# A change to a kernel

A Trainium2 kernel in Tile. Each change is traced through the code before it is run; then its result is given, and at the end why.

## The inputs

From the reference program:

~~~python
D_MODEL = 1024
BATCH = 1
SEQ = 512
DEPTH = 1
CHUNK = 64
ROPE_THETA = 10000.0
RMS_EPS = 1e-6
NEG_INF = -1e30
A_HEADS = 8
A_HEAD_DIM = 64
A_WIDTH = A_HEADS * A_HEAD_DIM
IDX_HEADS = 8
IDX_DIM = 64
IDX_ROPE_DIM = 32
TOPK_MAX = 256
SPARSE_Q_BLOCK = 32
B_HEADS = 8
B_NOPE_DIM = 64
B_ROPE_DIM = 32
B_QK_DIM = B_NOPE_DIM + B_ROPE_DIM
B_V_DIM = 64
B_WIDTH = B_HEADS * B_V_DIM
Q_LORA = 384
KV_LORA = 256
DENSE_Q_BLOCK = 128
D_MIX = A_WIDTH + B_WIDTH
IN_SPLITS = (A_WIDTH, A_WIDTH, A_WIDTH, A_WIDTH, IDX_HEADS * IDX_DIM, IDX_DIM, IDX_HEADS,
             Q_LORA, KV_LORA, B_ROPE_DIM, B_WIDTH)
D_IN = 4 * A_WIDTH + IDX_HEADS * IDX_DIM + IDX_DIM + IDX_HEADS + Q_LORA + KV_LORA + B_ROPE_DIM + B_WIDTH
kernel_name = "hybrid_dsa_mla_parallel_heads"
_drawn_inputs = setup_inputs
def setup_inputs(seed: int = 0) -> dict:
    key = jax.random.key(seed)
    ks = jax.random.split(key, 12)
    f32 = jnp.float32
    def gain(k, n):
        return 1.0 + 0.02 * jax.random.normal(k, (DEPTH, n), f32)
    x = jax.random.normal(ks[0], (BATCH, SEQ, D_MODEL), f32)
    norm_gain = gain(ks[1], D_MODEL)
    w_in = jax.random.normal(ks[2], (DEPTH, D_MODEL, D_IN), f32) * D_MODEL ** -0.5
    a_q_norm = gain(ks[3], A_HEAD_DIM)
    a_k_norm = gain(ks[4], A_HEAD_DIM)
    b_q_latent_norm = gain(ks[5], Q_LORA)
    b_kv_latent_norm = gain(ks[6], KV_LORA)
    w_uq = jax.random.normal(ks[7], (DEPTH, Q_LORA, B_HEADS * B_QK_DIM), f32) * Q_LORA ** -0.5
    w_ukv = jax.random.normal(ks[8], (DEPTH, KV_LORA, B_HEADS * (B_NOPE_DIM + B_V_DIM)), f32) * KV_LORA ** -0.5
    b_q_norm = gain(ks[9], B_QK_DIM)
    b_k_norm = gain(ks[10], B_QK_DIM)
    w_out = jax.random.normal(ks[11], (DEPTH, D_MIX, D_MODEL), f32) * D_MIX ** -0.5
    return {"x": x, "norm_gain": norm_gain, "w_in": w_in, "a_q_norm": a_q_norm,
            "a_k_norm": a_k_norm, "b_q_latent_norm": b_q_latent_norm,
            "b_kv_latent_norm": b_kv_latent_norm, "w_uq": w_uq, "w_ukv": w_ukv,
            "b_q_norm": b_q_norm, "b_k_norm": b_k_norm, "w_out": w_out}
def setup_inputs(seed=0):
    import zlib
    import numpy as np
    out = dict(_drawn_inputs(seed))
    spreads = {}
    factors = {'norm_gain': 6.317,
     'a_q_norm': 8.0,
     'a_k_norm': 8.0,
     'b_q_latent_norm': 8.0,
     'b_kv_latent_norm': 8.0,
     'b_q_norm': 8.0,
     'b_k_norm': 8.0}
    for name, (base, spread) in spreads.items():
        noise = np.random.default_rng([zlib.crc32(name.encode()), seed]).standard_normal(out[name].shape)
        drawn = base * np.exp(spread * noise) if base else spread * noise
        out[name] = __import__('jax').numpy.asarray(drawn.astype(out[name].dtype))
    for name, factor in factors.items():
        out[name] = (out[name] * factor).astype(out[name].dtype)
    return out
~~~

## The kernel

This version passes the check below.

~~~python
from contextlib import ExitStack
import numpy as np
import concourse.bass as bass
import concourse.tile as tile
from concourse import mybir
from concourse._compat import with_exitstack
F32 = mybir.dt.float32
F32R = mybir.dt.float32r
AF = mybir.ActivationFunctionType
OP = mybir.AluOpType
AX = mybir.AxisListType
S = 512
D = 1024
NT = S // 128
EPS = 1e-6
NEG = -1e30
TOPK = 128
COL = {"q_a": 0, "k_a": 512, "v_a": 1024, "g_a": 1536, "q_i": 2048, "k_i": 2560,
       "c_q": 2632, "c_kv": 3016, "k_rope": 3272, "g_b": 3304}
def constants():
    pos = np.arange(S, dtype=np.float32)
    def table(d):
        half = d // 2
        freqs = np.power(10000.0, -np.arange(half) * 2.0 / d).astype(np.float32)
        ang = (pos[:, None] * freqs[None, :]).astype(np.float64)
        c, s = np.cos(ang), np.sin(ang)
        t = np.stack([np.concatenate([c, c], 1), np.concatenate([-s, s], 1)], 1)
        return t.reshape(NT, 128, 2, d).transpose(1, 2, 0, 3).reshape(128, -1).astype(np.float32)
    q = np.arange(128)
    mask = np.where((q[None, :] // 64) <= (q[:, None] // 64), 0.0, NEG).astype(np.float32)
    wide = np.concatenate([np.zeros((128, 384), np.float32), mask], 1)
    return np.ascontiguousarray(
        np.concatenate([table(64), table(32), np.eye(128, dtype=np.float32), wide], 1))
@with_exitstack
def layer(ctx: ExitStack, tc: tile.TileContext, x, norm_gain, w_in, a_q_norm, a_k_norm, b_q_latent,
          b_kv_latent, w_uq, w_ukv, b_q_norm, b_k_norm, w_out, cst, out):
    nc = tc.nc
    P = ctx.enter_context(tc.tile_pool(name="sb", bufs=1))
    PS = ctx.enter_context(tc.tile_pool(name="ps", bufs=1, space=bass.MemoryType.PSUM))
    ctx.enter_context(tc.manual_schedule(engines={mybir.EngineType.PE}))
    BUFS = {"tmp": 5, "sml": 24, "b8": 4, "qk8": 4, "V": 2, "gm": 11, "bk": 4, "bq": 4, "pt2": 4, "pt1": 4, "wst": 3, "wh": 9,
            "wl": 9, "z0": 2, "z1": 2, "z2": 2, "z3": 2, "m8": 4}
    def sb(tag, shape, dt=F32, name=None):
        return P.tile(list(shape), dt, name=name or tag, tag=tag, bufs=BUFS[tag])
    def tmp(shape=(128, 512)):
        return sb("tmp", shape)
    def small(n):
        return sb("sml", (128, n))
    BANKS = {"mm": 3, "tr": 2, "sc": 2, "pv": 1}
    def psum(tag):
        return PS.tile([128, 512], F32, name=tag, tag=tag, bufs=BANKS[tag])
    def f32(ap):
        return ap.bitcast(F32)
    def rows(ap, n):
        return bass.AP(tensor=ap.tensor, offset=ap.offset, ap=[[0, 128], [1, n]])
    def tok(t):
        return slice(t * 128, t * 128 + 128)
    clock = [0.0]
    waiting = []
    def matmul(o, l, r, start, stop):
        nc.tensor.matmul(o, l, r, start=start, stop=stop)
        clock[0] += max(r.shape[-1], 128) * 0.417
    def transpose(o, i, idn):
        nc.tensor.transpose(o, i, idn)
        clock[0] += 107.0
    def later(ns, fn):
        waiting.append((clock[0] + ns, len(waiting), fn))
    def tick():
        while True:
            due = [w for w in waiting if w[0] <= clock[0]]
            if not due:
                return
            w = min(due, key=lambda e: e[:2])
            waiting.remove(w)
            w[2]()
    def settle():
        while waiting:
            w = min(waiting, key=lambda e: e[:2])
            waiting.remove(w)
            w[2]()
    def run(g):
        for _ in g:
            tick()
    def take(g, n):
        for _ in range(n):
            if next(g, None) is None:
                return
            yield 1
    def weave(*streams):
        live = [[g, n, 0] for g, n in streams]
        while live:
            s = min(live, key=lambda e: e[2] / e[1])
            if next(s[0], None) is None:
                live.remove(s)
            s[2] += 1
            tick()
    def low(g, offset):
        while True:
            with tc.high_priority(offset=-offset):
                if next(g, None) is None:
                    return
            yield 1
    def mm3(o, lh, ll, rh, rl, first, last):
        matmul(o, lh, rh, first, False)
        matmul(o, lh, rl, False, False)
        matmul(o, ll, rh, False, last)
    def mm2(o, l, rh, rl, first, last):
        matmul(o, l, rh, first, False)
        matmul(o, l, rl, False, last)
    xv = x.rearrange("(t p) d -> p t d", p=128)
    xin = [sb("qk8", (128, 2, D), name=f"xin{i}") for i in range(2)]
    ident = P.tile([128, 128], F32, name="ident")
    grow = tmp((16, 128))
    for t in range(NT):
        nc.sync.dma_start(xin[t // 2][:, t % 2], xv[:, t])
        if t == 1:
            nc.sync.dma_start(ident, cst[:, 768:896])
            nc.sync.dma_start(grow[0:8], norm_gain.rearrange("(k p) -> k p", p=128))
            nc.sync.dma_start(grow[8:11], b_q_latent.rearrange("(k p) -> k p", p=128))
            nc.sync.dma_start(grow[11:13], b_kv_latent.rearrange("(k p) -> k p", p=128))
    nhalf = P.tile([128, 8], F32, name="nhalf")
    nc.gpsimd.memset(nhalf, -0.5)
    ones = P.tile([128, 1], F32, name="ones")
    nc.gpsimd.memset(ones, 1.0)
    def rsqrt(dst, src):
        nc.gpsimd.tensor_tensor(dst, src, nhalf[:, :src.shape[-1]], op=OP.pow)
    AHEAD = 9
    A0 = 1
    X3 = 4
    X4 = 2
    IB = ("sc",)
    KT = (5, 3, 5, 6)
    I0, I1, I2 = 10, 6, 18
    SK = (1, 0, 0, 0, 1, 0)
    copies, used = [], [0]
    def first(ins, m=3):
        for c in copies[used[0] + 1 + m:]:
            tc.add_manual_dep(c.ins, ins.ins.name, mybir.DependencyInfo(
                mybir.DependencyClass.NoSync, mybir.DependencyReason.DATA), reason="order")
    NB, NK, LQ = 15, 6, 10000
    plan, where, done = [], {}, []
    IN = {"q_a": 0, "k_a": 512, "v_a": 1024, "g_a": 1536, "q_i": 2048, "g_b": 3304}
    def weight(name, eng="P"):
        part = None
        if "/" in name:
            name, part = name.split("/")
        if name in IN:
            w, k0, k1, c, n = w_in, 0, 8, IN[name], 512
        elif name == "c_q":
            w, k0, k1, c, n = w_in, 0, 8, 2632, 384
        elif name == "c_kv":
            w, k0, k1, c, n = w_in, 0, 8, 3016, 256
        elif name[:3] == "ukv":
            w, k0, k1, c, n = w_ukv, 0, 2, 512 * int(name[3]), 512
        elif name[:2] == "uq":
            w, k0, k1, c, n = w_uq, 0, 3, 384 * int(name[2]), 384
        else:
            k0, k1 = {"ob": (4, 8), "oa": (0, 3), "oz": (3, 4)}[name[:2]]
            w, c, n = w_out, 512 * int(name[2]), 512
        ks = list(range(k0, k1))
        if part:
            a, b = part.split(":")
            ks = ks[int(a):int(b)]
        for i, k in enumerate(ks):
            where[name, k - k0] = len(plan)
            plan.append((w, k, c, n, eng[i % len(eng)]))
    def chunk(w, k, c, n, eng):
        st = sb("wst", (128, n))
        nc.sync.dma_start(st, w[k * 128:(k + 1) * 128, c:c + n])
        h = sb("wh", (128, n), F32R)
        l = sb("wl", (128, n), F32R)
        copies.append(nc.scalar.copy(h, st))
        (nc.gpsimd if eng == "P" else nc.vector).tensor_tensor(l, st, f32(h), op=OP.subtract)
        return h, l
    def wt(name, i):
        j = where[name, i]
        used[0] = max(used[0], j)
        while len(done) < min(len(plan), j + AHEAD):
            done.append(chunk(*plan[len(done)]))
        return done[j]
    weight("q_i", "P")
    weight("c_kv", "P")
    weight("c_q", "P")
    for n in ("g_b/0:2", "ukv0", "g_b/2:3", "uq0", "g_b/3:5", "ukv1", "g_b/5:6", "uq1", "g_b/6:8"):
        weight(n, "PPD")
    for n in ("g_a", "q_a", "k_a", "v_a", "ob0", "ob1", "oa0", "oa1", "oz0", "oz1"):
        weight(n)
    def tok_jobs(name, nk, lh, ll, n, tiles, use):
        def job(t):
            def step(a, k):
                h, l = wt(name, k)
                mm3(a[:, :n], lh(k)[:, tok(t)], ll(k)[:, tok(t)], h[:, :n], l[:, :n], k == 0, k == nk - 1)
            return nk, step, lambda a: use(t, a)
        return [job(t) for t in tiles]
    def feat_jobs(name, nk, rh, rl, tiles, use):
        def job(c, m):
            def step(a, k):
                h, l = name(k) if callable(name) else wt(name, k)
                mm3(a[:m], h[:, c:c + m], l[:, c:c + m], rh(k), rl(k), k == 0, k == nk - 1)
            return nk, step, lambda a: use((c, m), a)
        return [job(c, m) for c, m in tiles]
    def stream(jobs, group=2, banks=("mm",), skew=True):
        order, start = [], 0
        for i, (nk, _, _) in enumerate(jobs):
            s = start if skew else start - start % nk
            order += [(s + k, i, k) for k in range(nk)]
            start += nk / group
        acc = {}
        for _, i, k in sorted(order):
            nk, step, use = jobs[i]
            if k == 0:
                acc[i] = psum(banks[i % len(banks)])
            step(acc[i], k)
            if k == nk - 1:
                use(acc.pop(i))
            yield 1
    wst = sb("qk8", (128, 8, 104), name="smw")
    wv = w_in.rearrange("(k p) c -> p k c", p=128)
    nc.sync.dma_start(wst[:, :, 0:32], wv[:, :, 3272:3304])
    nc.sync.dma_start(wst[:, :, 32:104], wv[:, :, 2560:2632])
    SWH, SWL = sb("V", (128, 8, 104), F32R, "swh"), sb("V", (128, 8, 104), F32R, "swl")
    gains = P.tile([128, 13], F32, name="gains")
    XH = [sb("b8", (128, 4, S), F32R, f"xh{i}") for i in range(2)]
    XL = [sb("b8", (128, 4, S), F32R, f"xl{i}") for i in range(2)]
    def xh(k):
        return XH[k // 4][:, k % 4]
    def xl(k):
        return XL[k // 4][:, k % 4]
    for t in range(NT):
        xt = xin[t // 2][:, t % 2]
        r = small(4)
        sq = tmp(), tmp()
        nc.scalar.activation(sq[0], xt[:, 0:512], AF.Square, accum_out=r[:, 0:1])
        nc.vector.tensor_tensor_reduce(sq[1], xt[:, 512:], xt[:, 512:], 1.0, 0.0, OP.mult, OP.add, r[:, 1:2])
        nc.vector.tensor_tensor(r[:, 2:3], r[:, 0:1], r[:, 1:2], op=OP.add)
        nc.vector.tensor_scalar(r[:, 2:3], r[:, 2:3], 1.0 / D, EPS, op0=OP.mult, op1=OP.add)
        rsqrt(r[:, 3:4], r[:, 2:3])
        nc.vector.tensor_scalar(xt, xt, r[:, 3:4], None, op0=OP.mult)
    nc.scalar.copy(SWH, wst)
    nc.gpsimd.tensor_tensor(SWL, wst, f32(SWH), op=OP.subtract)
    gp = psum("pv")
    transpose(gp[:, :13], grow[:13], ident[:13, :13])
    nc.scalar.copy(gains, gp[:, :13])
    xb = {}
    def x_turn(t):
        hf = t // 2
        if t % 2 == 0:
            xb[hf] = [psum(b) for b in (("mm", "tr", "sc", "tr"), ("sc", "mm", "mm", "pv"))[hf]]
        for k in range(8):
            c = (k % 2) * 256 + (t % 2) * 128
            transpose(xb[hf][k // 2][:, c:c + 128], xin[hf][:, t % 2, k * 128:k * 128 + 128], ident)
        for k in range(8 if t % 2 else 0):
            p = xb[hf][k // 2][:, (k % 2) * 256:(k % 2) * 256 + 256]
            h, l = [f(k)[:, hf * 256:hf * 256 + 256] for f in (xh, xl)]
            nc.scalar.activation(h, p, AF.Copy, scale=gains[:, k:k + 1])
            nc.vector.scalar_tensor_tensor(l, p, gains[:, k:k + 1], f32(h), op0=OP.mult, op1=OP.subtract)
    cs32 = P.tile([128, 2, NT, 32], F32, name="cs32")
    nc.sync.dma_start(cs32, cst[:, 512:768])
    wide = P.tile([128, 512], F32, name="wide")
    nc.sync.dma_start(wide, cst[:, 896:1408])
    gb = P.tile([128, 2, 96], F32, name="gb")
    nc.sync.dma_start(gb[:, 0], rows(b_q_norm, 96))
    nc.sync.dma_start(gb[:, 1], rows(b_k_norm, 96))
    ga = P.tile([128, 2, 64], F32, name="ga")
    nc.sync.dma_start(ga[:, 0], rows(a_q_norm, 64))
    nc.sync.dma_start(ga[:, 1], rows(a_k_norm, 64))
    def table(dst, raw, g, d):
        h = d // 2
        nc.gpsimd.tensor_tensor(dst[:, 0], raw[:, 0], g[:, None, :].to_broadcast([128, NT, d]), op=OP.mult)
        for a, b in ((0, h), (h, 0)):
            nc.gpsimd.tensor_tensor(dst[:, 1, :, a:a + h], raw[:, 1, :, a:a + h],
                                    g[:, None, b:b + h].to_broadcast([128, NT, h]), op=OP.mult)
    TB = [P.tile([128, 2, NT, 32], F32, name=f"tb{i}") for i in range(2)]
    TA = [P.tile([128, 2, NT, 64], F32, name=f"ta{i}") for i in range(2)]
    gqk = P.tile([128, 64], F32, name="gqk")
    def tables():
        raw = tmp((128, 2, NT, 64))
        nc.sync.dma_start(raw, cst[:, 0:512])
        for i in range(2):
            table(TB[i], cs32, gb[:, i, 64:96], 32)
        nc.gpsimd.tensor_tensor(gqk, gb[:, 0, 0:64], gb[:, 1, 0:64], op=OP.mult)
        for i in range(2):
            table(TA[i], raw, ga[:, i], 64)
    def halves(ap):
        return ap.rearrange("p h (s d) -> p h s d", s=2)
    def rope_mul(m1, m2, src, tab, t, heads, d):
        h = d // 2
        nc.vector.tensor_tensor(
            halves(m2), halves(src)[:, :, ::-1, :],
            tab[:, 1, t].rearrange("p (s d) -> p s d", s=2)[:, None].to_broadcast([128, heads, 2, h]), op=OP.mult)
        nc.vector.tensor_tensor(m1, src, tab[:, 0, t][:, None, :].to_broadcast([128, heads, d]), op=OP.mult)
    def split(h, l, p):
        nc.scalar.copy(h, p)
        return nc.vector.tensor_tensor(l, p, f32(h), op=OP.subtract)
    sm = P.tile([128, NT, 104], F32, name="sm")
    KIH = sb("z3", (128, S), F32R, "kih")
    KIL = sb("z3", (128, S), F32R, "kil")
    def use_small(_, a):
        st = tmp()
        nc.scalar.copy(st[:104], a[:104])
        def turn():
            p = psum("tr")
            for t in range(NT):
                transpose(p[:, t * 104:t * 104 + 104], st[:104, tok(t)], ident[:104, :104])
            nc.scalar.copy(sm.rearrange("p t c -> p (t c)"), p[:, :416])
            kid = tmp((128, NT, 128))
            k4 = kid.rearrange("p t (u d) -> p t u d", u=2)
            m = tmp((128, 2, NT, 32))
            src = sm[:, :, 32:64]
            nc.vector.tensor_tensor(m[:, 0], src, cs32[:, 0], op=OP.mult)
            nc.vector.tensor_tensor(halves(m[:, 1]), halves(src)[:, :, ::-1, :], halves(cs32[:, 1]), op=OP.mult)
            for u in range(2):
                nc.vector.tensor_tensor(k4[:, :, u, 0:32], m[:, 0], m[:, 1], op=OP.add)
                nc.vector.tensor_copy(k4[:, :, u, 32:64], sm[:, :, 64:96])
            def turn2():
                p = psum("tr")
                for t in range(NT):
                    transpose(p[:, tok(t)], kid[:, t], ident)
                split(KIH, KIL, p)
            later(3500, turn2)
        later(1500, turn)
    cq, ckv, cqs, ckvs = [], [], [], []
    def latent(a, gcol, hl, sqs, tag):
        h = sb(tag, (128, S), F32R, "lath")
        l = sb(tag, (128, S), F32R, "latl")
        sq = tmp()
        g = gains[:, gcol + len(hl):gcol + len(hl) + 1]
        nc.scalar.activation(sq, a, AF.Square)
        nc.scalar.activation(h, a, AF.Copy, scale=g)
        nc.vector.scalar_tensor_tensor(l, a, g, f32(h), op0=OP.mult, op1=OP.subtract)
        if sqs:
            nc.gpsimd.tensor_tensor(sqs[0], sqs[0], sq, op=OP.add)
        else:
            sqs.append(sq)
        hl.append((h, l))
    def lat_q(_, a):
        latent(a, 8, cq, cqs, "gm")
    def lat_kv(_, a):
        latent(a, 11, ckv, ckvs, "pt2")
    for t in (0, 1, 2):
        x_turn(t)
    sm_acc = psum("mm")
    def small_step(hf, k):
        c = slice(hf * 256, hf * 256 + 256)
        mm3(sm_acc[:104, c], SWH[:, k], SWL[:, k], xh(k)[:, c], xl(k)[:, c], k == 0, k == 7)
    for k in range(8):
        small_step(0, k)
        if k == X3:
            x_turn(3)
    HALF = slice(0, 64), slice(64, 128)
    QI = [sb("qk8", (128, 4, 384), F32R, f"qi{u}") for u in range(2)]
    def use_qi(t, a):
        q = tmp()
        q3 = q.rearrange("p (h d) -> p h d", h=8)
        m = tmp((128, 8, 32))
        first(nc.scalar.copy(q, a))
        rope_mul(q3[:, :, 0:32], m, q3[:, :, 0:32], cs32, t, 8, 32)
        nc.gpsimd.tensor_tensor(q3[:, :, 0:32], q3[:, :, 0:32], m, op=OP.add)
        def turn():
            p = psum("tr")
            for h in range(4):
                transpose(p[:, tok(h)], q[:, tok(h)], ident)
            p3 = p.rearrange("p (h c) -> p h c", h=4)
            for u in range(2):
                a, b = QI[u][HALF[u], :, tok(t - 1)], QI[u][HALF[1 - u], :, tok(t - 1)]
                split(a, b, p3[HALF[u]])
        later(3500, turn)
    qi_ = stream(tok_jobs("q_i", 8, xh, xl, 512, [1, 2, 3], use_qi), 3, skew=True)
    run(take(qi_, X4))
    for k in range(8):
        small_step(1, k)
        run(take(qi_, 1))
    use_small(None, sm_acc)
    run(qi_)
    tables()
    dve = [None]
    masks = {0: wide[:, 384:512]}
    ACC = {t: P.tile([128, (t + 1) * 128], F32, name=f"acc{t}") for t in (1, 2, 3)}
    def index():
        for t in (3, 2, 1):
            n = (t + 1) * 128
            acc = masks[t] = ACC[t]
            for h in range(8):
                u = h % 2
                p = psum(IB[h % len(IB)])
                matmul(p[:, :n], QI[u][:, h // 2, tok(t - 1)], KIH[:, :n], True, False)
                matmul(p[:, :n], QI[u][HALF[u], h // 2, tok(t - 1)], KIL[HALF[u], :n], False, True)
                r = tmp()
                nc.scalar.activation(r[:, :n], p[:, :n], AF.Relu)
                w = sm[:, t, 96 + h:97 + h]
                if h == 0:
                    nc.vector.tensor_scalar(acc, r[:, :n], w, None, op0=OP.mult)
                else:
                    nc.vector.scalar_tensor_tensor(acc, r[:, :n], w, acc, op0=OP.mult, op1=OP.add)
                yield 1
            dve[0] = nc.vector.scalar_tensor_tensor(acc, acc, 512 ** -0.5, wide[:, 512 - n:], op0=OP.mult, op1=OP.add).ins
    def topk():
        for _ in range(TOPK // 8):
            for t in (3, 2, 1):
                with tc.issue_after(dve[0]):
                    m = sb("m8", (128, 8))
                    nc.vector.max(m, masks[t])
                    dve[0] = nc.vector.match_replace(masks[t], m, masks[t], -3e38).ins
                yield 1
        for t in (1, 2, 3):
            nc.vector.tensor_scalar(masks[t], masks[t], -2e38, NEG, op0=OP.is_gt, op1=OP.mult)
    ix = index()
    lkv = stream(feat_jobs("c_kv", 8, xh, xl, [(0, 128), (128, 128)], lat_kv), 2, ("pv", "mm"), SK[1])
    lq = stream(feat_jobs("c_q", 8, xh, xl, [(0, 128), (128, 128), (256, 128)], lat_q), 3, skew=SK[2])
    run(take(lkv, I0))
    weave((lkv, 16 - I0), (take(ix, I1), I1))
    weave((take(lq, I2), I2), (ix, 24 - I1))
    tk = topk()
    rl = P.tile([128, 8], F32, name="rl")
    rl2 = P.tile([128, 8], F32, name="rl2")
    kr = P.tile([128, NT, 32], F32, name="kr")
    kb = P.tile([128, NT], F32, name="kb")
    def latent_scales():
        pss = psum("mm")
        for i, s in enumerate((cqs[0], ckvs[0])):
            for t in range(NT):
                nc.tensor.matmul(pss[:, 4 * i + t:4 * i + t + 1], s[:, tok(t)], ones, start=True, stop=True)
        t8 = small(8)
        nc.vector.tensor_scalar(t8[:, 0:4], pss[:, 0:4], 1.0 / 384, EPS, op0=OP.mult, op1=OP.add)
        nc.vector.tensor_scalar(t8[:, 4:8], pss[:, 4:8], 1.0 / 256, EPS, op0=OP.mult, op1=OP.add)
        rsqrt(rl, t8)
        nc.vector.scalar_tensor_tensor(rl2, rl, 1.0 / 96, rl, op0=OP.mult, op1=OP.mult)
    weave((lq, 24 - I2), (take(tk, KT[0]), KT[0]))
    gA, gB = [], []
    def gate_jobs(name, res):
        def use(_, a):
            g = sb("gm", (128, S), name="gate")
            nc.scalar.activation(g, a, AF.Tanh, scale=0.5)
            dve[0] = nc.vector.scalar_tensor_tensor(g, g, 1.0, a, op0=OP.add, op1=OP.mult).ins
            nc.gpsimd.tensor_scalar(g, g, 0.5, 0.0, op0=OP.mult, op1=OP.add)
            res.append(g)
        return feat_jobs(name, 8, xh, xl, [(i * 128, 128) for i in range(4)], use)
    gb_ = stream(gate_jobs("g_b", gB), 4, ("tr", "tr", "pv", "mm"), SK[3])
    later(4500, latent_scales)
    weave((take(gb_, 8), 8), (take(tk, KT[1]), KT[1]))
    settle()
    sq = tmp((128, 2, NT, 32))
    ssr = small(4)
    src = sm[:, :, 0:32]
    nc.scalar.activation(sq[:, 0], src, AF.Square)
    nc.vector.tensor_reduce(ssr, sq[:, 0], axis=AX.X, op=OP.add)
    nc.vector.tensor_scalar(kb, ssr, 1.0 / 96, EPS, op0=OP.mult, op1=OP.add)
    nc.vector.tensor_tensor(kr, src, TB[1][:, 0], op=OP.mult)
    nc.vector.tensor_tensor(halves(sq[:, 1]), halves(src)[:, :, ::-1, :], halves(TB[1][:, 1]), op=OP.mult)
    nc.vector.tensor_tensor(kr, kr, sq[:, 1], op=OP.add)
    KST, VB, QST = {}, {}, {}
    nqb = P.tile([128, NT, 8], F32, name="nqb")
    def up_kv(hf):
        K = KST[hf] = sb("qk8", (128, NT, 4, 96), name="kst")
        V = VB[hf] = sb("V", (128, NT, 4, 128), F32R, "vb")
        def use(t, a):
            a3 = a.rearrange("p (h d) -> p h d", h=4)
            sq = tmp((128, 4, 64))
            r = small(8)
            nc.scalar.activation(sq, a3[:, :, 0:64], AF.Square)
            nc.scalar.activation(V[:, t, :, 0:64], a3[:, :, 64:128], AF.Copy, scale=rl[:, 4 + t:5 + t])
            nc.scalar.copy(K[:, t, :, 0:64], a3[:, :, 0:64])
            nc.vector.tensor_reduce(r[:, 0:4], sq, axis=AX.X, op=OP.add)
            nc.vector.tensor_scalar(r[:, 0:4], r[:, 0:4], rl2[:, 4 + t:5 + t], kb[:, t:t + 1], op0=OP.mult, op1=OP.add)
            nc.vector.scalar_tensor_tensor(V[:, t, :, 64:128], a3[:, :, 64:128], rl[:, 4 + t:5 + t],
                                           f32(V[:, t, :, 0:64]), op0=OP.mult, op1=OP.subtract)
            rsqrt(r[:, 4:8], r[:, 0:4])
            nc.gpsimd.tensor_tensor(K[:, t, :, 64:96], kr[:, t][:, None, :].to_broadcast([128, 4, 32]),
                                    r[:, 4:8][:, :, None].to_broadcast([128, 4, 32]), op=OP.mult)
            nc.vector.tensor_scalar(r[:, 0:4], r[:, 4:8], rl[:, 4 + t:5 + t], None, op0=OP.mult)
            nc.vector.tensor_tensor(K[:, t, :, 0:64], K[:, t, :, 0:64],
                                    r[:, 0:4][:, :, None].to_broadcast([128, 4, 64]), op=OP.mult)
        yield from stream(tok_jobs(f"ukv{hf}", 2, lambda k: ckv[k][0], lambda k: ckv[k][1], 512, range(NT), use), 1, ("sc",))
    def up_q(hf):
        Q = QST[hf] = sb("qk8", (128, NT, 4, 96), name="qst")
        def use(t, a):
            a3 = a[:, :384].rearrange("p (h d) -> p h d", h=4)
            sq = tmp((128, 4, 96))
            r = small(8)
            m = tmp((128, 4, 32))
            nc.scalar.activation(sq, a3, AF.Square)
            rope_mul(Q[:, t, :, 64:96], m, a3[:, :, 64:96], TB[0], t, 4, 32)
            nc.vector.tensor_tensor(Q[:, t, :, 0:64], a3[:, :, 0:64], gqk[:, None, :].to_broadcast([128, 4, 64]), op=OP.mult)
            nc.vector.tensor_reduce(r[:, 0:4], sq, axis=AX.X, op=OP.add)
            nc.vector.tensor_scalar(r[:, 0:4], r[:, 0:4], rl2[:, t:t + 1], EPS, op0=OP.mult, op1=OP.add)
            rsqrt(r[:, 4:8], r[:, 0:4])
            nc.vector.tensor_scalar(nqb[:, t, hf * 4:hf * 4 + 4], r[:, 4:8], rl[:, t:t + 1], -(96 ** -0.5),
                                    op0=OP.mult, op1=OP.mult)
            nc.gpsimd.tensor_tensor(Q[:, t, :, 64:96], Q[:, t, :, 64:96], m, op=OP.add)
        yield from stream(tok_jobs(f"uq{hf}", 3, lambda k: cq[k][0], lambda k: cq[k][1], 384, range(NT), use), 1, ("sc",))
    def up(hf):
        yield from up_kv(hf)
        yield from up_q(hf)
    weave((up(0), 20), (take(gb_, 12), 12), (take(tk, KT[2]), KT[2]))
    weave((up(1), 20), (gb_, 12), (take(tk, KT[3]), KT[3]))
    PTB = [[(0, 0), (0, 1), (0, 2), (0, 3)], [(1, 1), (1, 2), (1, 3), (3, 3)], [(2, 2), (2, 3)]]
    def attention(heads, turn, score, mask, nq, V, gate, finish):
        Z, PT, OV = {}, {}, {}
        def qk(h, t):
            n = (t + 1) * 128
            sc = psum("sc")
            score(h, t, sc[:, :n], n)
            z = Z[h, t] = sb(f"z{t}", (128, n))
            r = small(4)
            dve[0] = nc.vector.tensor_tensor_reduce(z, sc[:, :n], mask(t), nq(h, t), 3e38, OP.add, OP.min, r[:, 0:1]).ins
            nc.scalar.activation(z, z, AF.Exp, bias=r[:, 0:1], scale=-1.0, accum_out=r[:, 1:2])
            nc.vector.reciprocal(r[:, 2:3], r[:, 1:2])
            if t == 3:
                nc.gpsimd.tensor_scalar(z, z, r[:, 2:3], 0.0, op0=OP.mult, op1=OP.add)
            else:
                nc.scalar.activation(z, z, AF.Copy, scale=r[:, 2:3])
        def pt(h, b):
            p = psum("tr")
            n = len(PTB[b]) * 128
            for i, (j, t) in enumerate(PTB[b]):
                transpose(p[:, tok(i)], Z[h, t][:, tok(j)], ident)
            tag = "pt2" if n == 512 else "pt1"
            ph, pl = sb(tag, (128, n), F32R, "ph"), sb(tag, (128, n), F32R, "pl")
            split(ph, pl, p[:, :n])
            PT[h, b] = ph, pl
        def pv(h, part):
            v = [V(h, j) for j in range(NT)]
            if part == 0:
                OV[h] = psum("pv")
                mm2(OV[h], v[0], *PT[h, 0], True, False)
                return
            o = OV[h]
            h1, l1 = PT[h, 1]
            mm2(o[:, 128:], v[1], h1[:, :384], l1[:, :384], False, False)
            mm2(o[:, 256:], v[2], *PT[h, 2], False, False)
            mm2(o[:, 384:], v[3], h1[:, 384:], l1[:, 384:], False, True)
            if h % 2 == 0:
                OV["ov"] = tmp()
            ov = OV["ov"]
            d, s = (slice(0, 64), slice(64, 128)) if h % 2 == 0 else (slice(64, 128), slice(0, 64))
            nc.scalar.copy(ov[d], o[s])
            nc.vector.tensor_tensor(ov[d], o[d], ov[d], op=OP.add)
            if h % 2:
                eng = nc.vector if not turn and h == n - 1 else nc.gpsimd
                eng.tensor_tensor(ov, ov, gate(h // 2), op=OP.mult)
                mh, ml = finish(h // 2)
                nc.scalar.copy(mh, ov)
                eng.tensor_tensor(ml, ov, f32(mh), op=OP.subtract)
        a, n = heads[0], heads[-1] + 1
        def ops(i):
            yield qk, i, 3
            if turn:
                yield turn, i + 1, 2
            yield pv, i - 2, 0
            yield qk, i, 2
            yield pt, i - 1, 0
            if turn:
                yield turn, i + 1, 1
            yield pv, i - 2, 1
            yield qk, i, 1
            yield pt, i - 1, 1
            yield qk, i, 0
            if turn:
                yield turn, i + 1, 0
            yield pt, i - 1, 2
        def drain():
            h = n - 1
            for f, h, x in ((pv, h - 1, 0), (pt, h, 2), (pv, h - 1, 1), (pt, h, 1), (pt, h, 0), (pv, h, 0), (pv, h, 1)):
                yield f, h, x
        for i in range(a, n + 1):
            for f, h, x in ops(i) if i < n else drain():
                if a <= h < n:
                    f(h, x)
                    yield 1
    BT = {}
    def turn_b(h, w):
        src, ts = (KST, range(NT)) if w == 2 else (QST, (2 * w, 2 * w + 1))
        n = len(ts) * 128
        p = psum("tr")
        for i, t in enumerate(ts):
            transpose(p[:96, tok(i)], src[h // 4][:, t, h % 4], ident)
        a, b = [sb("bk" if w == 2 else "bq", (96, n), F32R, x) for x in ("bh", "bl")]
        split(a, b, p[:96, :n])
        BT[h, w] = a, b
    def score_b(h, t, o, n):
        (qh, ql), (kh, kl) = BT[h, t // 2], BT[h, 2]
        mm3(o, qh[:, tok(t % 2)], ql[:, tok(t % 2)], kh[:, :n], kl[:, :n], True, True)
    MB = {}
    def finish_b(p):
        MB[p] = [sb("bk" if p == 3 else "gm", (128, S), F32R, x) for x in ("mbh", "mbl")]
        return MB[p]
    att_b = attention(range(8), turn_b, score_b, lambda t: wide[:, 512 - (t + 1) * 128:], lambda h, t: nqb[:, t, h:h + 1],
                      lambda h, j: VB[h // 4][:, j, h % 4], lambda p: gB[p], finish_b)
    A = {}
    nqa = P.tile([128, NT, 8], F32, name="nqa")
    def proj(name, tab):
        def use(t, a):
            q, m = tmp((128, 8, 64)), tmp((128, 8, 64))
            r = small(16)
            nc.scalar.copy(q, a.rearrange("p (h d) -> p h d", h=8))
            nc.scalar.activation(m, q, AF.Square)
            nc.vector.tensor_reduce(r[:, 0:8], m, axis=AX.X, op=OP.add)
            nc.vector.tensor_scalar(r[:, 0:8], r[:, 0:8], 1.0 / 64, EPS, op0=OP.mult, op1=OP.add)
            rsqrt(r[:, 8:16], r[:, 0:8])
            rope_mul(q, m, q, tab, t, 8, 64)
            nc.gpsimd.tensor_tensor(q, q, m, op=OP.add)
            if name == "q_a":
                dve[0] = nc.vector.tensor_scalar(nqa[:, t], r[:, 8:16], -0.125, None, op0=OP.mult).ins
            else:
                dve[0] = nc.vector.tensor_tensor(q, q, r[:, 8:16][:, :, None].to_broadcast([128, 8, 64]), op=OP.mult).ins
            def turn():
                p = psum("tr")
                q2 = q.rearrange("p h d -> p (h d)")
                for i in range(4):
                    transpose(p[:, tok(i)], q2[:, tok(i)], ident)
                if name not in A:
                    A[name] = [sb("qk8", (128, 4, S), F32R, name + x) for x in "hl"]
                H, L = A[name]
                split(H[:, :, tok(t)], L[:, :, tok(t)], p.rearrange("p (h c) -> p h c", h=4))
            later(LQ, turn)
        return tok_jobs(name, 8, xh, xl, 512, range(NT), use)
    VA = {}
    def proj_v():
        def use(t, a):
            a3 = a.rearrange("p (h d) -> p h d", h=8)
            if t % 2 == 0:
                VA[t // 2] = sb("V", (128, 2, 8, 128), F32R, "va")
            v = VA[t // 2][:, t % 2]
            dve[0] = split(v[:, :, 0:64], v[:, :, 64:128], a3).ins
        return tok_jobs("v_a", 8, xh, xl, 512, range(NT), use)
    fb = stream(gate_jobs("g_a", gA) + proj("q_a", TA[0]) + proj("k_a", TA[1]) + proj_v(), skew=SK[4])
    for w in (2, 1, 0):
        run(take(fb, 2))
        turn_b(0, w)
    run(take(fb, 2))
    weave((take(att_b, 84), 84), (take(fb, 56), 56), (take(tk, NB), NB))
    weave((att_b, 16), (take(fb, 16), 16))
    weave((take(fb, 16), 16), (take(tk, NK), NK))
    weave((take(fb, 24), 24), (tk, 48 - sum(KT) - NB - NK))
    MAH = sb("b8", (128, 4, S), F32R, "mah")
    MAL = sb("b8", (128, 4, S), F32R, "mal")
    def score_a(h, t, o, n):
        g, r = h // 2, slice(64 * (h % 2), 64 * (h % 2) + 64)
        (qh, ql), (kh, kl) = A["q_a"], A["k_a"]
        mm3(o, qh[r, g, tok(t)], ql[r, g, tok(t)], kh[r, g, :n], kl[r, g, :n], True, True)
    att_a = attention(range(8), None, score_a, lambda t: masks[t], lambda h, t: nqa[:, t, h:h + 1],
                      lambda h, j: VA[j // 2][:, j % 2, h], lambda p: gA[p], lambda p: (MAH[:, p], MAL[:, p]))
    OB = [sb("b8", (128, NT, 512), name="ob") for _ in range(2)]
    ov_ = out.rearrange("(t p) d -> p t d", p=128)
    for c in range(2):
        for t in range(NT):
            nc.sync.dma_start(OB[c][:, t], xv[:, t, c * 512:c * 512 + 512])
    def out_part(name, nk, mh, ml, last=False):
        jobs = []
        for c in range(2):
            def use(t, a, c=c):
                nc.vector.tensor_tensor(OB[c][:, t], a, OB[c][:, t], op=OP.add)
                if last:
                    nc.sync.dma_start(ov_[:, t, c * 512:c * 512 + 512], OB[c][:, t])
            jobs += tok_jobs(f"{name}{c}", nk, mh, ml, 512, range(NT), use)
        yield from stream(jobs, skew=SK[5])
    weave((fb, 8), (take(att_a, A0), A0))
    weave((take(att_a, 61 - A0), 61 - A0), (out_part("ob", 4, lambda k: MB[k][0], lambda k: MB[k][1]), 32))
    weave((att_a, 11), (out_part("oa", 3, lambda k: MAH[:, k], lambda k: MAL[:, k]), 18))
    run(out_part("oz", 1, lambda k: MAH[:, 3], lambda k: MAL[:, 3], True))
_INS = ["x", "norm_gain", "w_in", "a_q_norm", "a_k_norm", "b_q_latent_norm", "b_kv_latent_norm", "w_uq", "w_ukv",
        "b_q_norm", "b_k_norm", "w_out"]
def kernel(**inputs):
    import concourse.bacc as _bacc
    from concourse.bass_utils import run_bass_kernel_spmd as _run
    nc = _bacc.Bacc("TRN2", target_bir_lowering=False, num_devices=1)
    arrays, args = {}, []
    for name in _INS:
        a = np.ascontiguousarray(inputs[name])[0]
        arrays[f"in_{name}"] = a
        args.append(nc.dram_tensor(f"in_{name}", a.shape, mybir.dt.from_np(a.dtype), kind="ExternalInput").ap())
    c = constants()
    arrays["cst"] = c
    args.append(nc.dram_tensor("cst", c.shape, mybir.dt.from_np(c.dtype), kind="ExternalInput").ap())
    args.append(nc.dram_tensor("out", (S, D), F32, kind="ExternalOutput").ap())
    with tile.TileContext(nc, schedule_with_timeline_sim=True) as tc:
        layer(tc, *args)
    r = _run(nc, [arrays], core_ids=[0])
    return r.results[0]["out"].reshape(1, S, D)
~~~

## The check

Each version is built for the chip and then run in the instruction-level simulator with its race detector on. The run must end, and the outputs must be finite and agree with the reference within bounds. A version can fail by a data race, a semaphore race, a deadlock, NaN or inf, wrong values, a read of memory that it has not written, or a refusal by the build. The simulator fills memory that was never written with NaN and refuses most reads of bytes that still belong to an earlier tile. Tile gives a tile its slot at its first write; tiles of one tag take their slots in the order in which the code first writes them, while other ready work may be reordered; a deadlock over slots is found when the kernel is built. The race detector takes semaphore waits and drains, with what follows from them, as order. Queue order serves between TensorE's matmuls and transposes, except in the row-tile case below; on another engine it does not order a compute instruction's write after an earlier compute instruction's read, whatever the distance. It also counts as data races, when nothing orders them, two engines on one PSUM bank and 32-partition quadrant, reads included; two matmuls from different row tiles of one tiling mode into one bank and quadrant; and two Pool instructions in which different Q7 cores both read or both write the same 16 partitions, the cores being counted from each operand's start partition. A wait on an engine's compute instruction covers its earlier compute instructions. Most reads of SBUF or PSUM bytes last written under another tensor's name are refused, padding included.

## Change 1, to the kernel above

~~~diff
--- before.py
+++ after.py
@@ -127,7 +127,7 @@
     AHEAD = 9
     A0 = 1
     X3 = 4
-    X4 = 2
+    X4 = 4
     IB = ("sc",)
     KT = (5, 3, 5, 6)
     I0, I1, I2 = 10, 6, 18
~~~

### Trace

1. The diff has one hunk: `X4 = 2` becomes `X4 = 4`. `X4` is read once, in `run(take(qi_, X4))`, before the loop that interleaves `small_step(1, k)` with `run(take(qi_, 1))`. It moves matmuls of the `q_i` stream earlier in TensorE order. It touches PSUM tag `mm` (`"mm": 3`), the weight tags `wst`, `wh`, `wl`, and no shape or semaphore written by hand.

2. Stream order. `qi_` has three jobs (t = 1, 2, 3) with `nk` = 8, group 3, `skew=True`. The starts are 0, 2.67 and 5.33, from `start += nk / group`. Sorting (start + k) gives, as (job, k): 1:(0,0), 2:(0,1), 3:(0,2), 4:(1,0), 5:(0,3), 6:(1,1), 7:(0,4), 8:(1,2), 9:(0,5), 10:(2,0), 11:(1,3), 12:(0,6), 13:(2,1), 14:(1,4), 15:(0,7). Each `next` runs one step and then yields, so `take(g, n)` runs n steps. A job takes its bank at k == 0 by `acc[i] = psum(banks[i % len(banks)])`, and the default `banks` is `("mm",)`. Banks are therefore first written at steps 1, 4 and 10.

3. Operands of the moved steps. Could steps 3 and 4 read unwritten parts of `XH`/`XL`? Job 0 reads tokens 128..255, written when `x_turn(1)` ran. Job 1 reads tokens 256..383, written by the copies in `x_turn(3)`, which the first `small_step` loop calls at `if k == X3`. That loop ends before `run(take(qi_, X4))`, so the reads follow their writers.

4. Weights. Does the earlier consumption disturb the `wh` rotation? `wt` fills `done` to j + 9 on each call, and the sequence of `wt` calls is the stream's own. Chunk 9 takes the place of chunk 0 only after (2,0) has read chunk 0, under either value. The sequence is the same, so nothing new appears in these tags by itself.

5. Slots of `mm` before the stream. The uses in order are `xb[0][0]`, `xb[1][1]`, `xb[1][2]`, then `sm_acc = psum("mm")`. `xb[0][0]` is read out in `x_turn(1)`, which frees a slot for `sm_acc`. `xb[1][1]` and `xb[1][2]` are read out in `x_turn(3)`, which frees two for jobs 0 and 1. At step 4 all three slots are `sm_acc`, job 0 and job 1.

6. When can `sm_acc` be released? Its writers are `small_step(0, k)` and `small_step(1, k)`, k = 0..7, into columns 0..255 and 256..511 of the one tile. Its reader is `nc.scalar.copy(st[:104], a[:104])` in `use_small`. Release needs all of these, so it comes no earlier than the completion of `small_step(1, 7)` and that copy.

7. The loop with the old value. Two steps run first, and step 2 + k + 1 follows `small_step(1, k)`. Trip k = 7 is followed by step 10 = (2,0). At that point every writer of `sm_acc` is ahead on TensorE. The copy runs on ScalarE, which can proceed without (2,0), so the old value just fits.

8. The loop with the new value. Four steps run first: (0,0), (0,1), (0,2), (1,0). After `small_step(1, 0)` comes step 5 = (0,3). After `small_step(1, 4)` comes step 9 = (0,5). After `small_step(1, 5)` comes step 10 = (2,0), which takes a fourth `mm` tile. `small_step(1, 6)` and `small_step(1, 7)` still lie behind it.

9. Can any slot free itself for (2,0)? `sm_acc` needs `small_step(1, 6)` and `(1, 7)`, both later on TensorE. Job 0 needs (0,7), which is step 15. Job 1 needs (1,7), later still. Could the scheduler move those matmuls ahead of (2,0)? `tc.manual_schedule(engines={mybir.EngineType.PE})` holds TensorE to the written order, so they cannot pass. The matmul (2,0) waits for a release that can only come from matmuls queued behind it.

10. Other remedies in the code. `later` and `tick` add no reader that frees an `mm` tile: `use_small` has not been called at this point, and `use_qi` runs only at k = 7. The tags `tr`, `sc` and `pv` are separate slots, and `qi_` does not use them.

11. Weighing: the wait is circular on every schedule, because three live accumulators hold three banks while a fourth is first written. The operands and weights show no fault met before it. The forecast is a slot deadlock on tag `mm`, found as the kernel is built.

Verdict before the run: it deadlocks (chance of passing: 3 in 100).

### Result

The version deadlocked.

~~~text
DeadlockException: Deadlock detected!
Tile ob_3225 (needed by I-3227, InstDMACopy from kernel.py::647) is waiting for a slot of tag 'b8' of pool 'sb' (bufs=4); all of that tag's slots are held by xh0_85, xh1_86, xl0_87, xl1_88.
Tile mm_378 (needed by I-379, InstMatmult from kernel.py::61) is waiting for a slot of tag 'mm' (without tag= or offset=, a tile's tag is its name) of pool 'ps' (bufs=3); all of that tag's slots are held by mm_196, mm_247, mm_323.
Tile wst_348 (needed by I-349, InstDMACopy from kernel.py::169) is waiting for a slot of tag 'wst' (without tag= or offset=, a tile's tag is its name) of pool 'sb' (bufs=3); all of that tag's slots are held by wst_305, wst_314, wst_330.
Tile wh_307 (needed by I-309, InstTensorCopy from kernel.py::172) is waiting for a slot of tag 'wh' (without tag= or offset=, a tile's tag is its name) of pool 'sb' (bufs=9); all of that tag's slots are held by wh_250, wh_256, wh_262, wh_268, wh_274, wh_280, wh_286, wh_292, wh_298.
If the tiles on a line above must be live at the same time, raise bufs= for their tag or give some of them another tag.
  line 676, in kernel: with tile.TileContext(nc, schedule_with_timeline_sim=True) as tc:
~~~

## Trying a fix

Steps 8 and 9 found this fault: `mm_378` is the tile of (2,0), refused while `mm_196`, likely `sm_acc`, and `mm_247` and `mm_323`, likely jobs 0 and 1, fill `bufs=3`. A repair must give job 2 a bank outside `mm`; `sc` is idle there.

~~~diff
--- before.py
+++ after.py
@@ -366,5 +366,5 @@
                 split(a, b, p3[HALF[u]])
         later(3500, turn)
-    qi_ = stream(tok_jobs("q_i", 8, xh, xl, 512, [1, 2, 3], use_qi), 3, skew=True)
+    qi_ = stream(tok_jobs("q_i", 8, xh, xl, 512, [1, 2, 3], use_qi), 3, ("mm", "mm", "sc"), True)
     run(take(qi_, X4))
     for k in range(8):
~~~

Job 2 now waits only for an `sc` slot, and both earlier `sc` tiles are read out in `x_turn(1)` and `x_turn(3)`, so (2,0) can start before `sm_acc` is finished. `index` first takes `sc` later, after job 2's reader is written. The new risk is the shifted order of `turn` and `use_qi` over five `tmp` slots; `st` and the rope temporaries free themselves without later matmuls, so it looks small. Chance of passing: 92 in 100.

The patched version passed the check.

The run confirms that job 2 in `sc` removes the deadlock with `X4 = 4` kept; the patched version was not run on a chip. It cures the fault and gives up an `sc` slot until job 2 is read out. The try's statement that a repair must give job 2 a bank outside `mm` is too strict: ending the loop's `run(take(qi_, 1))` after k = 4 would put (2,0) behind `small_step(1, 7)` again, though that was not run. The forecast has `st` freed without later TensorE work, but `transpose(p[:, t * 104:t * 104 + 104], st[:104, tok(t)], ident[:104, :104])` in `turn` reads it, and `transpose(p[:, tok(h)], q[:, tok(h)], ident)` reads the `q` of `use_qi`.

## Why change 1 failed

The rule comes from the code and the message: on a TensorE held to the written order, a first write may wait for a slot only if some holder can be released without TensorE instructions behind that write. Before the change, `X4 = 2` put step 10 just after `small_step(1, 7)`, so only the ScalarE copy in `use_small` was still to come, and it needs nothing behind step 10.

On a chip. The build stops while the instructions are being ordered, so no program exists and nothing reaches a chip.

The trace in hindsight. The forecast was right. Steps 8 and 9 decided it: (2,0) comes after `small_step(1, 5)`, and every release lies behind it in the fixed TensorE order. Step 4's statement that the weight tags add nothing by themselves also holds: the `wh` and `wst` lines of the message are likely consequences, since chunk 0 waits for (2,0). The failing run settles that nothing else freed an `mm` slot, and the patched version passes with only job 2's bank changed, which also bears out steps 3 and 4 on operands and weights.

To carry over. When a change shifts how far one matmul stream runs ahead of another on a manually ordered TensorE, number the steps that first write a PSUM tile, and check that at each one, if the tag's slots are full, some holder can finish with only the TensorE instructions already ahead of it, other engines being free to run theirs.
